# A change to a kernel

A Trainium2 kernel in raw Bass. Each change is traced through the code before it is run; then its result is given, and at the end why.

## The inputs

From the reference program:

~~~python
D_MODEL = 1024
BATCH = 1
SEQ = 512
DEPTH = 1
DEC_BATCH = 1
DEC_SEQ = 256
PAST_LEN = 128
D_MIX = D_MODEL
ATTN_WIDTH = D_MIX // 2
POOL_WIDTH = D_MIX - ATTN_WIDTH
V_HEAD_DIM = 128
MLA_HEADS = ATTN_WIDTH // V_HEAD_DIM
QK_NOPE_DIM = 128
QK_ROPE_DIM = 64
QK_DIM = QK_NOPE_DIM + QK_ROPE_DIM
Q_LORA_RANK = 384
KV_LORA_RANK = 256
ROPE_THETA = 10000.0
Q_BLOCK = 128
POOL_WINDOWS = (2, 4, 8, 16)
N_POOL_GROUPS = len(POOL_WINDOWS)
POOL_CH = POOL_WIDTH // N_POOL_GROUPS
IN_WIDTH = Q_LORA_RANK + KV_LORA_RANK + QK_ROPE_DIM + POOL_WIDTH
N_GROUPS = 4
EXPERTS_PER_GROUP = 8
N_EXPERTS = N_GROUPS * EXPERTS_PER_GROUP
TOP_K = 2
EXPERT_HIDDEN = 256
EPS = 1e-6
kernel_name = "hymba_mla_pool_hmoe_encoder"
_drawn_inputs = setup_inputs
def setup_inputs(seed: int = 0) -> dict:
    key = jax.random.key(seed)
    ks = jax.random.split(key, 22)
    f32 = jnp.float32
    def nrm(k, shape, fan_in):
        return jax.random.normal(k, shape, f32) * (fan_in ** -0.5)
    def gain(k, shape):
        return 1.0 + 0.1 * jax.random.normal(k, shape, f32)
    return {
        "x_prompt": jax.random.normal(ks[0], (BATCH, SEQ, D_MODEL), f32),
        "x_sample": jax.random.normal(ks[1], (DEC_BATCH, DEC_SEQ, D_MODEL), f32),
        "g_attn_norm": gain(ks[2], (DEPTH, D_MODEL)),
        "w_in": nrm(ks[3], (DEPTH, D_MODEL, IN_WIDTH), D_MODEL),
        "g_q_lat": gain(ks[4], (DEPTH, Q_LORA_RANK)),
        "g_kv_lat": gain(ks[5], (DEPTH, KV_LORA_RANK)),
        "w_uq": nrm(ks[6], (DEPTH, Q_LORA_RANK, MLA_HEADS * QK_DIM), Q_LORA_RANK),
        "w_ukv": nrm(ks[7], (DEPTH, KV_LORA_RANK, MLA_HEADS * (QK_NOPE_DIM + V_HEAD_DIM)), KV_LORA_RANK),
        "g_q_head": gain(ks[8], (DEPTH, QK_DIM)),
        "g_k_head": gain(ks[9], (DEPTH, QK_DIM)),
        "w_pool": nrm(ks[10], (DEPTH, N_POOL_GROUPS, POOL_CH, POOL_CH), POOL_CH),
        "pool_scale": gain(ks[11], (DEPTH, POOL_WIDTH)),
        "w_out": nrm(ks[12], (DEPTH, D_MIX, D_MODEL), D_MIX),
        "g_ffn_norm": gain(ks[13], (DEPTH, D_MODEL)),
        "w_group_router": nrm(ks[14], (DEPTH, D_MODEL, N_GROUPS), D_MODEL),
        "b_group_router": 0.01 * jax.random.normal(ks[15], (DEPTH, N_GROUPS), f32),
        "w_expert_router": nrm(ks[16], (DEPTH, D_MODEL, N_EXPERTS), D_MODEL),
        "b_expert_router": 0.01 * jax.random.normal(ks[17], (DEPTH, N_EXPERTS), f32),
        "w_gate": nrm(ks[18], (DEPTH, N_EXPERTS, D_MODEL, EXPERT_HIDDEN), D_MODEL),
        "w_up": nrm(ks[19], (DEPTH, N_EXPERTS, D_MODEL, EXPERT_HIDDEN), D_MODEL),
        "w_down": nrm(ks[20], (DEPTH, N_EXPERTS, EXPERT_HIDDEN, D_MODEL), EXPERT_HIDDEN),
    }
def setup_inputs(seed=0):
    import zlib
    import numpy as np
    out = dict(_drawn_inputs(seed))
    spreads = {}
    factors = {'g_q_lat': 3.152,
     'g_q_head': 3.731,
     'g_k_head': 3.481,
     'b_group_router': 46.914,
     'b_expert_router': 4.928}
    for name, (base, spread) in spreads.items():
        noise = np.random.default_rng([zlib.crc32(name.encode()), seed]).standard_normal(out[name].shape)
        drawn = base * np.exp(spread * noise) if base else spread * noise
        out[name] = __import__('jax').numpy.asarray(drawn.astype(out[name].dtype))
    for name, factor in factors.items():
        out[name] = (out[name] * factor).astype(out[name].dtype)
    return out
~~~

## The kernel

This version passes the check below. Parts that the changes do not touch are left out, as marked.

~~~python
from contextlib import ExitStack
import numpy as np
import concourse.bass as bass
from concourse import mybir
from concourse.alu_op_type import AluOpType as ALU
F32 = mybir.dt.float32
F32R = mybir.dt.float32r
BF16 = mybir.dt.bfloat16
I32 = mybir.dt.int32
U32 = mybir.dt.uint32
ACT = mybir.ActivationFunctionType
AX = mybir.AxisListType
P = 128
D = 1024
KD = D // P
SEQS = (512, 256)
T = sum(SEQS)
NT = T // P
FIRST = (0, SEQS[0] // P)
TILES = tuple(s // P for s in SEQS)
H = 4
DN, DR, DV = 128, 64, 128
DQK = DN + DR
RQ, RKV = 384, 256
KQ, KKV = RQ // P, RKV // P
NU = 512
NG, GC = 4, 128
# ... lines 28 to 31 left out
EG, EPG = 4, 8
E = EG * EPG
FH = 256
LANE = 64
PAIRS = E // 2
PASSES = T // LANE
# ... lines 38 to 40 left out
SCALE = float(DQK) ** -0.5
BIG = 1e30
C_ID, C_LTRI, C_IOTA = 0, P, 2 * P
# ... lines 44 to 46 left out
def host_constants():
# ... lines 48 to 56 left out
    rope = np.concatenate([cos, sin, cos, sin], -1).astype(np.float32)
# ... lines 58 to 68 left out
        for kind in range(3):
# ... lines 70 to 73 left out
    tokens = (np.arange(P)[:, None] + P * np.arange(NT)[None, :]).astype(np.int32)
    slots = np.broadcast_to((T + np.arange(2 * LANE))[None, :, None], (PASSES, 2 * LANE, PAIRS))
    slots = np.ascontiguousarray(slots.reshape(-1, 1).astype(np.int32))
    zeros = np.zeros((P, D), np.float32)
# ... lines 78 to 84 stand in the diff
        def sem(name):
            return ctx.enter_context(nc.semaphore(name))
        def region(size, *groups):
            got = []
            for group in groups:
                with ExitStack() as one:
                    used = 0
                    for name, shape, dt in group:
                        got.append(one.enter_context(nc.sbuf_tensor(name, shape, dt)))
                        used += (int(np.prod(shape[1:])) * (2 if dt == BF16 else 4) + 31) // 32 * 32
                    assert used <= size, (group[0][0], used, size)
            hold = group[0][0] + "_region"
# ... lines 97 to 110 stand in the diff
            W_BYTES,
            [("expert_w1", [P, 2, 3, 2 * D], F32)],
# ... lines 113 to 115 left out
        (qT, kT, w_in_hi, o_hi, pool_hi, w_out_hi, pool_lo0, w2, xT, s_act, hid, hT) = region(
            2 * H * T * 4 + KD * IN_W * 4,
            [("qT", [P, H, T], F32), ("kT", [P, H, T], F32), ("w_in_hi", [P, KD, IN_W], F32R)],
            [("o_hi", [P, H, T], F32R), ("pool_hi", [P, NG, T], F32R), ("w_out_hi", [P, KD, D], F32R),
# ... lines 120 to 134 stand in the diff
            [("w_uq_hi", [P, KQ, H * DQK], F32R), ("w_ukv_sb", [P, KKV, H * (DN + DV)], F32),
             ("x_sb", [P, 2, D], F32), ("aT_hi", [P, KD, P], F32R),
# ... lines 137 to 154 left out
        V_ATTN, V_Q, V_KV, V_NOPE, V_POOL = 0, KD, KD + KQ, KD + KQ + KKV, KD + KQ + KKV + 2
        ps = ctx.enter_context(nc.psum_tensor("ps", [P, 8, 512], F32))
        ident = consts[:, C_ID:C_ID + P]
# ... lines 158 to 162 left out
        gains_in, setup_dram = sem("gains_in"), sem("setup_dram")
# ... lines 164 to 167 left out
        x_res_in, g_ffn_in = sem("x_res_in"), sem("g_ffn_in")
# ... lines 169 to 185 left out
        s_ready, row_max, neg_max, exp_done, recip_done, p_done, p_tr = (
            sem(n) for n in ("s_ready", "row_max", "neg_max", "exp_done", "recip_done", "p_done", "p_tr"))
# ... lines 188 to 194 stand in the diff
        wts_done, val_done, slot_a_done, slot_b_done, slot_mm = (
# ... lines 196 to 202 stand in the diff
                self.o = o
                self.gathered = [sem(f"{prefix}gathered{b}") for b in range(3 if o == 0 else 1)]
                self.x_tr, self.x_act, self.x_dve = sem(prefix + "x_tr"), sem(prefix + "x_act"), sem(prefix + "x_dve")
                self.gu_mm, self.silu_done = sem(prefix + "gu_mm"), sem(prefix + "silu_done")
                self.gate_done, self.hid_done = sem(prefix + "gate_done"), sem(prefix + "hid_done")
                self.h_tr, self.hT_done, self.y_mm = sem(prefix + "h_tr"), sem(prefix + "hT_done"), sem(prefix + "y_mm")
                self.y_act, self.y_dve, self.added = sem(prefix + "y_act"), sem(prefix + "y_dve"), sem(prefix + "added")
        main, over = PassSignals("main_", 0), PassSignals("more_", 1)
# ... lines 211 to 222 left out
        def load_pair(sp, j, b, parts=range(6)):
            for n in parts:
                what, lane = n // 2, n % 2
                if n >= 3:
                    sp.wait_ge(part_in[n - 3], 16 * (j + 1))
                elif not (isinstance(j, int) and j == 0):
                    sp.wait_ge(part_in[n + 3], 16 * j)
                name, k = ("w_gate", "w_up", "w_down")[what], 2 if what == 2 else KD
                src = a[name][0, bass.ds(PAIRS * lane + j, 1)].rearrange("e (p k) f -> p (e k f)", k=k)
                sp.dma_start(weights[b][:, lane, what, :], src).then_inc(part_in[n], 16)
# ... lines 233 to 261 left out
        def pT_copy(eng, m, u):
# ... lines 263 to 267 left out
            dst = pT[:, u, 0:TILES[s], qt * P:(qt + 1) * P]
            src = ps[:, 4 + u, 0:SEQS[s]].rearrange("p (c t) -> p c t", c=TILES[s])
# ... lines 270 to 276 left out
        def o_copy(eng, m, u):
            eng.wait_ge(pv_done, 2 * last_of_head.index(m) + u + 1)
            place, n, h = o_place(m)
            if u == 0:
                eng.activation(o_hi[:, h, place], ps[:, 6, 0:n], ACT.Copy).then_inc(o_act, 1)
            else:
                eng.tensor_copy(o_hi[:, h + 1, place], ps[:, 7, 0:n]).then_inc(o_dve, 1)
        def o_split(dve, m):
            g = last_of_head.index(m)
            place, n, h = o_place(m)
            for u, high_done in ((1, o_dve), (0, o_act)):
# ... lines 288 to 294 stand in the diff
            def load_x(i):
                sp.dma_start(x_sb[:, i % 2, :], x_dram(i)).then_inc(x_in[i % 2], 16)
            load_x(0)
            sp.dma_start(consts[:, :], a["consts"]).then_inc(consts_in, 16)
            for k in range(KD):
                sp.dma_start(w_in_raw[:, k, :], a["w_in"][0, k * P:(k + 1) * P, :]).then_inc(w_row_in[k], 16)
# ... lines 301 to 313 stand in the diff
                small += [(g_rope[:, 2 * n, :], g.partition_broadcast(P)),
                          (g_rope[:, 2 * n + 1, 0:half], g[:, half:DR].partition_broadcast(P)),
                          (g_rope[:, 2 * n + 1, half:DR], g[:, 0:half].partition_broadcast(P))]
            with nc.allow_non_contiguous_dma(reason="a few hundred short rows"):
# ... lines 318 to 326 stand in the diff
                load_x(i)
            sp.wait_ge(kv_mm, NT)
# ... lines 329 to 337 left out
            for k in range(KD):
                if k >= 3:
                    sp.wait_ge(w_out_lo_done, k - 2)
# ... lines 341 to 379 stand in the diff
            sp.reg_mov(more, 0)
            def refill(j, b):
                todo = sp.value_load(counts_i[0:1, 3, bass.ds(j - 3, 1)], min_val=0, max_val=PASSES - 1)
                sp.reg_add(more, more, todo)
                passes = sp.snap(more)
                def used(kind):
                    sp.wait_ge(kind(main), j - 2)
                    sp.wait_ge(kind(over), passes)
# ... lines 388 to 397 left out
        def _(pe):
            def x_transposes(i):
# ... lines 400 to 403 left out
                for k in range(KD):
                    mm = pe.transpose(ps[:, k // 4, (k % 4) * P:(k % 4 + 1) * P], x_sb[:, i % 2, k * P:(k + 1) * P], ident)
                    if k % 4 == 3:
                        mm.then_inc(x_tr, 1)
            def split_product(dst, ks, l_hi, l_lo, r_hi, r_lo, first=True, last=True, lo_ready=None):
# ... lines 409 to 413 left out
                for k in ks:
                    mm = pe.matmul(dst, l_lo(k), r_hi(k), start=False, stop=(last and k == ks[-1]))
# ... lines 416 to 605 left out
            def out_part(i, n, pool_part):
# ... lines 607 to 616 left out
                mm = split_product(dst, range(H, KD), lambda k: pool_hi[:, k - H, t],
# ... lines 618 to 620 left out
            def h_transposes(i, half):
# ... lines 622 to 624 left out
                for k in range(4):
                    c = half * 512 + k * P
                    mm = pe.transpose(ps[:, 4, k * P:(k + 1) * P], h_sb[:, i % 2, c:c + P], ident)
                mm.then_inc(a2_tr, 1)
            def logits(i, half):
# ... lines 630 to 635 left out
                for k in range(4 * half, 4 * half + 4):
                    mm = pe.matmul(ps[:, 7, 0:EG + E], a2T[:, k, :], w_router[:, k, :], start=(k == 0), stop=(k == KD - 1))
                if half == 1:
                    mm.then_inc(lg_mm, 1)
            def ranks(i):
                pe.wait_ge(mask_done, i + 1)
                if i >= 1:
                    pe.wait_ge(pos_done, i)
                pe.matmul(ps[:, 6, 0:E], ones_bf, m_sum[:, 0, :], start=True, stop=False)
# ... lines 645 to 653 stand in the diff
                out_part(i, 0, False)
# ... lines 655 to 672 left out
            slots(NT - 1)
            pe.wait_ge(pos_done, NT)
            pe.matmul(ps[:, 6, 128:128 + E], ones_bf, m_sum[:, 0, :], start=True, stop=True).then_inc(total_mm, 1)
            pe.wait_ge(counts_done, 1)
# ... lines 677 to 684 stand in the diff
                pe.wait_ge(q.x_dve, n + 1)
                for g in range(2):
                    if q is main:
                        for lane in range(2):
                            pe.wait_ge(part_in[2 * g + lane], 16 * (n + 1))
                    for k in range(KD):
                        for lane in range(2):
                            r = slice(lane * LANE, (lane + 1) * LANE)
                            mm = pe.matmul(ps[r, 2, g * FH:(g + 1) * FH], xT[:, q.o, k, r], w_gu(b, lane, k, g),
                                           start=(k == 0), stop=(k == KD - 1))
                mm.then_inc(q.gu_mm, 1)
            def hidden_transposes(q, n):
                pe.wait_ge(q.hid_done, n + 1)
                for k in range(2):
                    mm = pe.transpose(ps[:, 3, k * P:(k + 1) * P], hid[:, q.o, k, :], ident)
                mm.then_inc(q.h_tr, 1)
            def down(q, b, n):
                pe.wait_ge(q.hT_done, n + 1)
                for half in range(2):
                    for k in range(2):
                        for lane in range(2):
                            r = slice(lane * LANE, (lane + 1) * LANE)
                            mm = pe.matmul(ps[r, 4 + half, :], hT[:, q.o, k, r], w_dn(b, lane, k, half),
# ... lines 708 to 733 left out
        def _(act):
# ... lines 735 to 767 left out
            for i in range(NT):
                S = stats[:, i, :]
# ... lines 770 to 814 left out
            for m, (s, hp, qt) in enumerate(units):
                n = SEQS[s]
                for u in range(2):
# ... lines 818 to 821 left out
                    act.activation(p_sb[:, w % 4, 0:n], ps[:, 2 * (m % 2) + u, 0:n], ACT.Exp, bias=a_stat[:, w % 4, 1:2],
                                   scale=SCALE, accum_out=a_stat[:, w % 4, 2:3]).then_inc(exp_done, 1)
# ... lines 824 to 840 left out
            def route_exps(i):
                act.wait_ge(exp_in, 2 * i + 1)
                if i >= 1:
                    act.wait_ge(wts_done, i)
                act.activation(route_f[:, 160:164], route_f[:, 128:132], ACT.Exp, bias=route_f[:, 176:177],
                               accum_out=route_f[:, 177:178]).then_inc(route_exp, 1)
                act.wait_ge(exp_in, 2 * i + 2)
                act.activation(route_f[:, 179:180], route_f[:, 178:179], ACT.Exp).then_inc(route_exp, 1)
            def square_h(i, half):
                act.wait_ge(h_done, 2 * i + half + 1)
                if i >= 1:
                    act.wait_ge(h_rstd, i)
                act.activation(h_junk[:, half * 512:(half + 1) * 512], h_sb[:, i % 2, half * 512:(half + 1) * 512], ACT.Square,
                               scale=1.0 / 32.0, accum_out=route_f[:, 400 + half:401 + half]).then_inc(h_sq, 1)
            def hT_out(i, half):
                act.wait_ge(a2_tr, 2 * i + half + 1)
                if i >= 1:
# ... lines 858 to 877 stand in the diff
                    route_exps(i - 1)
                hT_out(i, 0)
# ... lines 880 to 918 stand in the diff
            run_pairs(act, pair)
        @block.vector
        def _(dve):
            steps = {"rope": 0, "route": 0}
            def link(kind, signal, ins):
                steps[kind] += 1
                ins.then_inc(signal, 1)
                dve.wait_ge(signal, steps[kind])
# ... lines 927 to 957 left out
                link("rope", rope_step, dve.tensor_tensor(t[:, 1, :, half:DR], x[:, :, 0:half], hi, ALU.mult))
# ... lines 959 to 969 left out
            for i in range(NT):
                S = stats[:, i, :]
                pt = i - FIRST[0 if i < FIRST[1] else 1]
                cT_copy(i)
                if i == 0:
# ... lines 975 to 979 left out
                    dve.wait_ge(gains_in, 16 * N_GAINS)
                    for n in range(4):
# ... lines 982 to 987 stand in the diff
                    aT_low(i + 1)
                if i >= 1:
                    dve.wait_ge(r_tr, i)
                    dve.tensor_copy(rT[:, :, (i - 1) * P:i * P], ps[:, 7, :].rearrange("p (n t) -> p n t", n=4)).then_inc(rT_done, 1)
# ... lines 992 to 999 left out
                dve.tensor_tensor(q_x[:, :, :].rearrange("t (b h) w -> t b h w", b=2), q[:, :, :, DN:],
                                  r.to_broadcast([P, 2, 2, DR]), ALU.mult).then_inc(qx_done, 1)
# ... lines 1002 to 1060 left out
                                             scalar=gains[:, V_POOL + g:V_POOL + g + 1], in1=pool_hi[:, g, place].bitcast(F32),
                                             op0=ALU.mult, op1=ALU.subtract).then_inc(mix_done, 1)
            RF = route_f
            dve.wait_ge(d_mm, NG)
            dve.memset(RF[:, 128:136], -3e38).then_inc(bf_set, 1)
            dve.wait_ge(g_ffn_in, 48)
            def residual(i, n):
                if n == 0:
# ... lines 1069 to 1087 stand in the diff
                dve.wait_ge(lg_mm, i + 1)
                dve.wait_ge(h_rstd, i + 1)
# ... lines 1090 to 1107 left out
                step(dve.max(RF[:, 144:152], RF[:, 192:192 + E]))
                dve.tensor_tensor(RF[:, 178:179], RF[:, 145:146], RF[:, 144:145], ALU.subtract).then_inc(exp_in, 1)
                step(dve.max_index(route_u[:, 8:16], RF[:, 144:152], RF[:, 192:192 + E]))
                step(dve.tensor_copy(RF[:, 182:184], route_u[:, 8:10]))
# ... lines 1112 to 1118 stand in the diff
                dve.tensor_scalar(RF[:, 188:189], RF[:, 182:183], float(PAIRS), float(LANE), ALU.is_ge, ALU.mult)
                step(dve.tensor_scalar(RF[:, 189:190], RF[:, 182:183], float(PAIRS), float(LANE * PAIRS - PAIRS), ALU.is_ge, ALU.mult))
            def route_weights(i):
# ... lines 1122 to 1134 stand in the diff
                dve.wait_ge(mask_done, i + 1)
                rank = ps[:, 6, 0:E]
                for c in range(2):
                    ins = dve.tensor_tensor_reduce(out=RF[:, 320 + E * c:320 + E * (c + 1)], in0=RF[:, 224 + E * c:224 + E * (c + 1)],
# ... lines 1139 to 1146 left out
                if i >= 1:
                    dve.wait_ge(slot_mm, i)
# ... lines 1149 to 1161 left out
            for i in range(NT):
# ... lines 1163 to 1166 left out
                residual(i, 1)
                if i >= 1:
# ... lines 1169 to 1176 stand in the diff
            table_place(NT - 1)
            dve.wait_ge(slot_mm, NT)
            for lane in range(2):
                r = slice(lane * LANE, (lane + 1) * LANE)
                dve.tensor_scalar(idx_all[r, 0:PAIRS], ps[r, 5, PAIRS * lane:PAIRS * (lane + 1)], spare_row[r], None,
                                  ALU.add).then_inc(idx_done, 1)
# ... lines 1183 to 1189 stand in the diff
            c = RF[0:1, 224:224 + E]
            link("route", route_step, dve.tensor_copy(c, ps[0:1, 6, 128:128 + E]))
            cp = c.rearrange("t (l j) -> t l j", l=2)
            link("route", route_step, dve.tensor_tensor(RF[0:1, 256:256 + PAIRS], cp[:, 0, :], cp[:, 1, :], ALU.max))
            link("route", route_step, dve.tensor_scalar(RF[0:1, 288:288 + PAIRS], RF[0:1, 256:256 + PAIRS], -1.0, 0.0, ALU.add, ALU.max))
            link("route", route_step, dve.tensor_copy(counts_i[0:1, 0, :], RF[0:1, 288:288 + PAIRS]))
            dve.tensor_scalar(counts_i[0:1, 3, :], counts_i[0:1, 0, :], 6, None, ALU.arith_shift_right).then_inc(counts_done, 1)
            dve.wait_ge(counts_done, 1)
            dve.wait_ge(idx_done, 5)
# ... lines 1199 to 1216 stand in the diff
                dve.wait_ge(q.h_tr, n + 1)
                dve.tensor_copy(hT[:, q.o, :, :], ps[:, 3, 0:FH].rearrange("p (k t) -> p k t", k=2)).then_inc(q.hT_done, 1)
            def y_copy(q, n, buf):
                dve.wait_ge(q.y_mm, n + 1)
                y_free(dve, q, n)
                dve.tensor_copy(y_sb[:, buf, 512:1024], ps[:, 5, :]).then_inc(q.y_dve, 1)
# ... lines 1223 to 1243 left out
        def _(pool):
            steps = [0]
            def step(ins):
# ... lines 1247 to 1252 stand in the diff
            def x_part(i):
                S = stats[:, i, :]
# ... lines 1255 to 1259 left out
            for i in range(NT):
                S = stats[:, i, :]
# ... lines 1262 to 1280 left out
            for k in range(KD):
                pool.wait_ge(w_out_hi_done, k + 1)
# ... lines 1283 to 1288 stand in the diff
                    pool.indirect_dma_start(
                        out=slot_table, out_offset=bass.IndirectOffsetOnAxis(ap=idx_pos[:, i, c:c + 1], axis=0),
                        in_=tok_ids[:, i:i + 1], in_offset=None).then_inc(slots_stored, 16)
            def h_part(i):
                pool.wait_ge(h_sq, 2 * (i + 1))
                step(pool.tensor_scalar(route_f[:, 402:403], route_f[:, 400:401], EPS, route_f[:, 401:402], ALU.add, ALU.add))
                pool.tensor_tensor(route_f[:, 404 + i:405 + i], route_f[:, 402:403], neg_half[:, 0:1], ALU.pow).then_inc(h_rstd, 1)
            for i in range(NT):
# ... lines 1297 to 1312 stand in the diff
            def more_gathers():
                gather(more_rows[:, :], table, idx_now[:, 6:7], over.gathered[0])
                gather(more_gate[:, :], gate_table, idx_now[:, 6:7], over.gathered[0])
# ... lines 1316 to 1319 left out
            def set_idx(col, j):
                pool.tensor_copy(idx_now[:, col:col + 1], idx_all[:, bass.ds(j, 1)]).then_inc(idx_set, 1)
# ... lines 1322 to 1328 left out
            def more_gather(j, p):
                src = slot_table.rearrange("(a s j) c -> a s (j c)", s=2 * LANE, j=PAIRS)
# ... lines 1331 to 1351 left out
            def pair(j, i, b, last):
# ... lines 1353 to 1372 left out
                if not last:
                    first_more_gather(j + 1)
            def add_count(j):
# ... lines 1376 to 1381 stand in the diff
            pool.wait_ge(counts_done, 1)
            pool.wait_ge(gates_stored, 16 * NT)
# ... lines 1384 to 1386 left out
            pool.wait_ge(main.added, 16 * PAIRS)
            pool.wait_ge(main.gathered[PAIRS % 3], 16 * (PAIRS // 3 + 1))
# ... lines 1389 to 1407 left out
~~~

## The check

Each version is built for the chip and then run in the instruction-level simulator with its race detector on. The run must end, and the outputs must be finite and agree with the reference within bounds. A version can fail by a data race, a semaphore race, a deadlock, NaN or inf, wrong values, a read of memory that it has not written, or a refusal by the build. The simulator fills memory that was never written with NaN and refuses most reads of bytes that still belong to an earlier tile. The race detector takes semaphore waits and drains, with what follows from them, as order. Queue order serves between TensorE's matmuls and transposes, except in the row-tile case below; on another engine it does not order a compute instruction's write after an earlier compute instruction's read, whatever the distance. It also counts as data races, when nothing orders them, two engines on one PSUM bank and 32-partition quadrant, reads included; two matmuls from different row tiles of one tiling mode into one bank and quadrant; and two Pool instructions in which different Q7 cores both read or both write the same 16 partitions, the cores being counted from each operand's start partition. A wait on an engine's compute instruction covers its earlier compute instructions. Most reads of SBUF or PSUM bytes last written under another tensor's name are refused, padding included.

## Change 1, to the kernel above

~~~diff
--- before.py
+++ after.py
@@ -78,7 +78,7 @@
     return {"consts": c, "rope": rope, "band": band.reshape(P, -1), "tokens": tokens, "slots": slots, "zeros": zeros}
 def build(nc, a, out):
     table = nc.dram_tensor("token_rows", [T, D], F32, kind="Internal").ap()
-    gate_table = nc.dram_tensor("token_gates", [T, E], F32, kind="Internal").ap()
+    gate_table = nc.dram_tensor("token_gates", [T, E + 1], F32, kind="Internal").ap()
     slot_table = nc.dram_tensor("slot_tokens", [PASSES * BLOCK, 1], I32, kind="Internal").ap()
     ctx = ExitStack()
     with ctx:
@@ -97,14 +97,15 @@
             ctx.enter_context(nc.sbuf_tensor(hold, [P, size // 4], F32))
             return got
         (consts, bf_consts, gains, tok_ids, neg_half, idx_pos, counts_i, m_sum, w_router, g_router,
-         idx_all, idx_more, idx_now, gate_all, gate, gate_rows) = region(
-            4448,
+         idx_all, idx_more, idx_now, gate_all, gate, gate_rows, g_x) = region(
+            4608,
             [("consts_sb", [P, C_W], F32), ("bf_consts", [P, 2, P], BF16), ("gains", [P, N_VEC], F32),
              ("tok_ids", [P, NT], I32), ("neg_half", [P, 8], F32),
              ("idx_pos", [P, NT, 2], I32), ("counts_i", [1, 4, PAIRS], I32), ("m_sum", [P, 2, E], BF16),
              ("w_router", [P, KD, EG + E], F32), ("g_router", [P, KD], F32),
              ("idx_all", [P, PAIRS + 1], I32), ("idx_more", [P, PAIRS], I32), ("idx_now", [P, 7], I32),
-             ("gate_all", [P, PAIRS], F32), ("gate", [P, 4], F32), ("gate_rows", [P, 2, E], F32)])
+             ("gate_all", [P, PAIRS, 2], F32), ("gate", [P, 4, 2], F32), ("gate_rows", [P, 2, E + 1], F32),
+             ("g_x", [P, KD], F32)])
         ATT_FLOATS = 12 * 512 + 2 * T + NG * 3 * BANDW + NG * GC + 16
         W_BYTES = 2 * (2 * KD * FH + 2 * D) * 4
         (w1, w_in_raw, w_uq_raw, w_in_lo, w_uq_lo, q_x, w_out_lo, o_lo, w_out_raw0) = region(
@@ -120,15 +121,15 @@
              ("pool_lo0", [P, 2, T], F32R)],
             [("expert_w2", [P, 2, 3, 2 * D], F32), ("xT", [P, 2, KD, P], F32), ("s_act", [P, 2, FH], F32),
              ("hid", [P, 2, 2, P], F32), ("hT", [P, 2, 2, P], F32)])
-        (rT, v_sb, u_sb, x_res, h_sb, rows, a2T, g_ffn, route_f, route_u, route_i, h_junk, r_bias, slot_a, slot_b,
+        (rT, v_sb, u_sb, x_res, h_sb, a2T, route_f, route_u, route_i, h_junk, r_bias, slot_a, slot_b,
          g_rows, more_rows, more_gate, y_sb) = region(
             3 * H * T * 4,
             [("rT", [P, 4, T], F32), ("v_sb", [P, NT, H * DV], F32), ("u_sb", [P, NT, NU], F32)],
-            [("x_res", [P, D], F32), ("h_sb", [P, 2, D], F32), ("rows", [P, 2, D], F32),
-             ("a2T", [P, KD, P], F32), ("g_ffn", [P, D], F32), ("route_f", [P, 420], F32),
+            [("x_res", [P, D], F32), ("h_sb", [P, 2, D], F32),
+             ("a2T", [P, KD, P], F32), ("route_f", [P, 420], F32),
              ("route_u", [P, 24], U32), ("route_i", [P, 2, 2], I32), ("h_junk", [P, D], F32), ("r_bias", [P, EG + E], F32),
-             ("slot_a", [P, 2, P], F32), ("slot_b", [P, 2, 2 * E], F32)],
-            [("g_rows", [P, 3, D], F32), ("more_rows", [P, D], F32), ("more_gate", [P, E], F32), ("y_sb", [P, 4, D], F32)])
+             ("slot_a", [P, 2, P], F32), ("slot_b", [P, 2, 3, E], F32)],
+            [("g_rows", [P, 3, D], F32), ("more_rows", [P, D], F32), ("more_gate", [P, E + 1], F32), ("y_sb", [P, 4, D], F32)])
         (w_uq_hi, w_ukv, x_sb, aT_hi, aT_lo, cn, cT_hi, cT_lo, cT_kv, junk, q_n, q_r, k_n, k_raw, k_r, rope_t, rope_k,
          rope_tab, stats, p_sb, pT, dT, band, w_pool, a_stat, w_out_raw1, w_out_raw2, _, pool_lo2, w0) = region(
             57472,
@@ -188,7 +189,7 @@
         pT_act, pT_dve = sem("pT_act"), sem("pT_dve")
         pv_done, o_act, o_dve, o_lo_done = sem("pv_done"), sem("o_act"), sem("o_dve"), sem("o_lo_done")
         d_mm, dT_done, mix_mm, mix_done = sem("d_mm"), sem("dT_done"), sem("mix_mm"), sem("mix_done")
-        o_mm, h_done, h_sq, h_rstd, a2_done = (sem(n) for n in ("o_mm", "h_done", "h_sq", "h_rstd", "a2_done"))
+        o_mm, h_done, h_sq, h_rstd = (sem(n) for n in ("o_mm", "h_done", "h_sq", "h_rstd"))
         a2_tr, a2T_done, lg_mm, lg_bias = (sem(n) for n in ("a2_tr", "a2T_done", "lg_mm", "lg_bias"))
         route_step, route_exp, exp_in = (sem(n) for n in ("route_step", "route_exp", "exp_in"))
         mask_done, rank_mm, pos_done, gates_done = (sem(n) for n in ("mask_done", "rank_mm", "pos_done", "gates_done"))
@@ -196,7 +197,7 @@
             sem(n) for n in ("wts_done", "val_done", "slot_a_done", "slot_b_done", "slot_mm"))
         h_stored, rows_stored, gates_stored, slots_stored = (
             sem(n) for n in ("h_stored", "rows_stored", "gates_stored", "slots_stored"))
-        total_mm, counts_done, last_scaled = sem("total_mm"), sem("counts_done"), sem("last_scaled")
+        total_mm, counts_done, router_in = sem("total_mm"), sem("counts_done"), sem("router_in")
         idx_done, idx_rest_in, idx_set = sem("idx_done"), sem("idx_rest_in"), sem("idx_set")
         class PassSignals:
             def __init__(self, prefix, o):
@@ -288,7 +289,8 @@
                 dve.wait_ge(high_done, g + 1)
                 dve.tensor_tensor(o_lo[:, h + u, place], ps[:, 6 + u, 0:n], o_hi[:, h + u, place].bitcast(F32),
                                   ALU.subtract).then_inc(o_lo_done, 1)
-        N_GAINS = 11
+        N_GAINS = 7
+        N_ROUTER = 5
         block = ctx.enter_context(nc.Block())
         @block.sync
         def _(sp):
@@ -301,13 +303,7 @@
             load_x(1)
             sp.dma_start(w_uq_raw[:, :, :], a["w_uq"][0].rearrange("(k p) n -> p k n", k=KQ)).then_inc(w_uq_in, 16)
             sp.dma_start(w_ukv[:, :, :], a["w_ukv"][0].rearrange("(k p) n -> p k n", k=KKV)).then_inc(w_ukv_in, 16)
-            small = [
-                (rope_tab[:, :, :, :].rearrange("p n t r -> p (n t r)"), a["rope"]),
-                (tok_ids[:, :], a["tokens"]),
-                (w_router[:, :, 0:EG], a["w_group_router"][0].rearrange("(k p) n -> p k n", k=KD)),
-                (w_router[:, :, EG:], a["w_expert_router"][0].rearrange("(k p) n -> p k n", k=KD)),
-                (g_router[:, :], a["g_ffn_norm"][0].rearrange("(k p) -> p k", k=KD)),
-            ]
+            small = [(rope_tab[:, :, :, :].rearrange("p n t r -> p (n t r)"), a["rope"])]
             half = DR // 2
             for n, name in enumerate(("g_q_head", "g_k_head")):
                 g = a[name][0:1, DN:DQK]
@@ -318,9 +314,6 @@
                 for dst, src in small:
                     sp.dma_start(dst, src).then_inc(gains_in, 16)
             assert len(small) == N_GAINS
-            sp.dma_start(slot_table.rearrange("(a b) c -> a (b c)", a=P),
-                         a["slots"].rearrange("(a b) c -> a (b c)", a=P)).then_inc(setup_dram, 16)
-            sp.dma_start(out[T:T + P, :], a["zeros"]).then_inc(setup_dram, 16)
             for i in range(2, NT):
                 sp.wait_ge(x_sq, i - 1)
                 sp.wait_ge(x_tr, 2 * (i - 1))
@@ -341,39 +334,18 @@
                 sp.dma_start(w_out_raw[k % 3][:, :], a["w_out"][0, k * P:(k + 1) * P, :]).then_inc(w_row_in[k], 16)
             sp.wait_ge(d_mm, NG)
             sp.dma_start(x_res[:, :], x_dram(0)).then_inc(x_res_in, 16)
-            sp.dma_start(g_ffn[:, :], a["g_ffn_norm"].partition_broadcast(P)).then_inc(g_ffn_in, 16)
             sp.dma_start(r_bias[:, 0:EG], a["b_group_router"].partition_broadcast(P)).then_inc(g_ffn_in, 16)
             sp.dma_start(r_bias[:, EG:], a["b_expert_router"].partition_broadcast(P)).then_inc(g_ffn_in, 16)
             sp.wait_ge(mix_mm, NG)
             sp.wait_ge(dT_done, 2 * NG)
             sp.wait_ge(w_out_lo_done, KD)
             load_pair(sp, 0, 0)
-            def store_rows(i):
-                sp.wait_ge(a2_done, i + 1)
-                if i >= 1:
-                    sp.wait_ge(rows_stored, 16 * i)
-                sp.dma_start(table[i * P:(i + 1) * P, :], rows[:, i % 2, :]).then_inc(rows_stored, 16)
-            def store_gates(i):
-                sp.wait_ge(gates_done, i + 1)
-                if i >= 1:
-                    sp.wait_ge(gates_stored, 16 * i)
-                sp.dma_start(gate_table[i * P:(i + 1) * P, :], gate_rows[:, i % 2, :]).then_inc(gates_stored, 16)
             for i in range(NT):
                 sp.wait_ge(h_done, 2 * (i + 1))
                 sp.dma_start(out[i * P:(i + 1) * P, :], h_sb[:, i % 2, :]).then_inc(h_stored, 16)
                 if i + 1 < NT:
                     sp.dma_start(x_res[:, :], x_dram(i + 1)).then_inc(x_res_in, 16)
-                else:
-                    load_pair(sp, 1, 1, range(2))
-                if i >= 1:
-                    store_rows(i - 1)
-                if i >= 2:
-                    store_gates(i - 2)
-            store_rows(NT - 1)
-            store_gates(NT - 2)
-            store_gates(NT - 1)
-            sp.wait_ge(main.gathered[0], 16)
-            load_pair(sp, 1, 1, range(2, 6))
+            load_pair(sp, 1, 1)
             load_pair(sp, 2, 2)
             sp.wait_ge(counts_done, 1)
             more = sp.alloc_register("more_total")
@@ -645,9 +617,9 @@
                 pe.matmul(ps[:, 6, 0:E], ltri_bf, m_sum[:, 1, :], start=False, stop=True).then_inc(rank_mm, 1)
             def slots(i):
                 pe.wait_ge(slot_a_done, i + 1)
-                pe.wait_ge(slot_b_done, 2 * (i + 1))
+                pe.wait_ge(slot_b_done, 3 * (i + 1))
                 for c in range(2):
-                    mm = pe.matmul(ps[:, 5, 0:2 * E], slot_a[:, c, :], slot_b[:, c, :], start=(i == 0 and c == 0),
+                    mm = pe.matmul(ps[:, 5, 0:3 * E], slot_a[:, c, :], slot_b[:, c, :, :].rearrange("t n e -> t (n e)"), start=(i == 0 and c == 0),
                                    stop=(i == NT - 1 and c == 1))
                 mm.then_inc(slot_mm, 1)
             for i in range(NT):
@@ -677,8 +649,9 @@
             def gather_transposes(q, src, landed, uses):
                 pe.wait_ge(landed, 16 * uses)
                 banks = 0 if q is main else 6
+                blocks = src.rearrange("t (p k) -> t k p", k=KD)
                 for k in range(KD):
-                    mm = pe.transpose(ps[:, banks + k // 4, (k % 4) * P:(k % 4 + 1) * P], src[:, k * P:(k + 1) * P], ident)
+                    mm = pe.transpose(ps[:, banks + k // 4, (k % 4) * P:(k % 4 + 1) * P], blocks[:, k, :], ident)
                 mm.then_inc(q.x_tr, 1)
             def gate_up(q, b, n):
                 pe.wait_ge(q.x_act, n + 1)
@@ -858,20 +831,30 @@
                     act.wait_ge(lg_mm, i)
                 act.activation(a2T[:, 4 * half:4 * half + 4, :], ps[:, 4, :].rearrange("p (k t) -> p k t", k=4),
                                ACT.Copy).then_inc(a2T_done, 1)
+            def store_row(i):
+                if i >= 1:
+                    act.wait_ge(rows_stored, 16 * i)
+                act.dma_start(table[i * P:(i + 1) * P, :], h_sb[:, i % 2, :]).then_inc(rows_stored, 16)
+            def store_gates(i):
+                act.wait_ge(gates_done, i + 1)
+                if i >= 1:
+                    act.wait_ge(gates_stored, 16 * i)
+                act.dma_start(gate_table[i * P:(i + 1) * P, :], gate_rows[:, i % 2, :]).then_inc(gates_stored, 16)
+            def slot_part(i, n, col):
+                for c in range(2):
+                    ins = act.activation(slot_b[:, c, n, :], route_f[:, 224 + E * c:224 + E * (c + 1)], ACT.Copy,
+                                         scale=route_f[:, col(c):col(c) + 1])
+                ins.then_inc(slot_b_done, 1)
             def slot_gates(i):
+                act.wait_ge(mask_done, i + 1)
+                if i >= 1:
+                    act.wait_ge(slot_mm, i)
+                slot_part(i, 2, lambda c: 404 + i)
                 act.wait_ge(wts_done, i + 1)
-                if i >= 1:
-                    act.wait_ge(slot_mm, i)
-                for c in range(2):
-                    ins = act.activation(slot_b[:, c, E:2 * E], route_f[:, 224 + E * c:224 + E * (c + 1)], ACT.Copy,
-                                         scale=route_f[:, 185 + c:186 + c])
-                ins.then_inc(slot_b_done, 1)
+                slot_part(i, 1, lambda c: 410 + c)
             def slot_values(i):
                 act.wait_ge(val_done, i + 1)
-                for c in range(2):
-                    ins = act.activation(slot_b[:, c, 0:E], route_f[:, 224 + E * c:224 + E * (c + 1)], ACT.Copy,
-                                         scale=route_f[:, 396 + c:397 + c])
-                ins.then_inc(slot_b_done, 1)
+                slot_part(i, 0, lambda c: 396 + c)
             for i in range(NT):
                 square_h(i, 0)
                 if i >= 1:
@@ -880,39 +863,40 @@
                 if i >= 1:
                     slot_gates(i - 1)
                 square_h(i, 1)
+                store_row(i)
                 hT_out(i, 1)
                 if i >= 1:
                     slot_values(i - 1)
+                    store_gates(i - 1)
             last = NT - 1
-            act.wait_ge(h_rstd, NT)
-            act.wait_ge(h_sq, 2 * NT)
-            act.activation(h_junk[:, :].rearrange("t (k p) -> t p k", k=KD),
-                           h_sb[:, last % 2, :].rearrange("t (p k) -> t p k", k=KD), ACT.Copy,
-                           scale=route_f[:, 404 + last:405 + last]).then_inc(last_scaled, 1)
             route_exps(last)
             slot_gates(last)
             slot_values(last)
+            store_gates(last)
             act.wait_ge(counts_done, 1)
             def x_copy(q, n):
                 act.wait_ge(q.x_tr, n + 1)
                 bank = 0 if q is main else 6
-                act.activation(xT[:, q.o, 0:4, :], ps[:, bank, :].rearrange("p (k t) -> p k t", k=4), ACT.Copy).then_inc(q.x_act, 1)
-            def silu(q, n):
+                for k in range(4):
+                    ins = act.activation(xT[:, q.o, k, :], ps[:, bank, k * P:(k + 1) * P], ACT.Copy, scale=g_x[:, k:k + 1])
+                ins.then_inc(q.x_act, 1)
+            def silu(q, n, g):
                 act.wait_ge(q.gu_mm, n + 1)
-                act.activation(s_act[:, q.o, :], ps[:, 2, 0:FH], ACT.Silu).then_inc(q.silu_done, 1)
+                act.wait_ge(q.gate_done, (n + 1) if q is main else 3 * (n + 1))
+                act.activation(s_act[:, q.o, :], ps[:, 2, 0:FH], ACT.Silu, scale=gate[:, g, 1:2]).then_inc(q.silu_done, 1)
             def y_copy(q, n, buf):
                 act.wait_ge(q.y_mm, n + 1)
                 y_free(act, q, n)
                 act.activation(y_sb[:, buf, 0:512], ps[:, 4, :], ACT.Copy).then_inc(q.y_act, 1)
             more_passes = passes_counter(act)
             def pair(j, i, b, last):
-                silu(main, j)
+                silu(main, j, b)
                 if not last:
                     x_copy(main, j + 1)
                 y_copy(main, j, b)
                 def again(n, p):
                     x_copy(over, n)
-                    silu(over, n)
+                    silu(over, n, 3)
                     y_copy(over, n, 3)
                 more_passes(j, again)
             x_copy(main, 0)
@@ -982,6 +966,8 @@
                         dve.tensor_tensor(rope_tab[:, n, :, :], rope_tab[:, n, :, :],
                                           g_rope[:, n, :].unsqueeze(1).to_broadcast([P, 4, DR]), ALU.mult).then_inc(tables_set, 1)
                     dve.wait_ge(tables_set, 4)
+                if i == 1:
+                    dve.wait_ge(router_in, 16 * N_ROUTER)
                     dve.tensor_tensor(w_router[:, :, :], w_router[:, :, :],
                                       g_router[:, :].unsqueeze(2).to_broadcast([P, KD, EG + E]), ALU.mult).then_inc(tables_set, 1)
                 if 1 <= i < NT - 1:
@@ -1069,19 +1055,12 @@
                     dve.wait_ge(x_res_in, 16 * (i + 1))
                     if i >= 2:
                         dve.wait_ge(h_stored, 16 * (i - 1))
-                        dve.wait_ge(a2_done, i - 1)
+                        dve.wait_ge(rows_stored, 16 * (i - 1))
                         dve.wait_ge(h_sq, 2 * (i - 1))
                         dve.wait_ge(a2_tr, 2 * (i - 1))
                 dve.wait_ge(o_mm, 2 * i + n + 1)
                 dve.tensor_tensor(h_sb[:, i % 2, n * 512:(n + 1) * 512], ps[:, 2 * (i % 2) + n, :], x_res[:, n * 512:(n + 1) * 512],
                                   ALU.add).then_inc(h_done, 1)
-            def second_norm(i):
-                dve.wait_ge(h_rstd, i + 1)
-                if i >= 2:
-                    dve.wait_ge(rows_stored, 16 * (i - 1))
-                dve.scalar_tensor_tensor(out=rows[:, i % 2, 0:D].rearrange("t (k p) -> t p k", k=KD),
-                                         in0=h_sb[:, i % 2, :].rearrange("t (p k) -> t p k", k=KD), scalar=route_f[:, 404 + i:405 + i],
-                                         in1=g_ffn[:, :].rearrange("t (p k) -> t p k", k=KD), op0=ALU.mult, op1=ALU.mult).then_inc(a2_done, 1)
             def step(ins):
                 link("route", route_step, ins)
             def route(i):
@@ -1112,7 +1091,7 @@
                 if i >= 1:
                     dve.wait_ge(rank_mm, i)
                     dve.wait_ge(pos_done, i)
-                    dve.wait_ge(slot_b_done, 2 * i)
+                    dve.wait_ge(slot_b_done, 3 * i)
                 dve.tensor_scalar(RF[:, 224:224 + E], iota, RF[:, 182:183], None, ALU.is_equal)
                 step(dve.tensor_scalar(RF[:, 256:256 + E], iota, RF[:, 183:184], None, ALU.is_equal))
                 dve.tensor_tensor(m_sum[:, 1, :], RF[:, 224:224 + E], RF[:, 256:256 + E], ALU.add).then_inc(mask_done, 1)
@@ -1122,13 +1101,15 @@
                 dve.wait_ge(route_exp, 2 * (i + 1))
                 step(dve.tensor_scalar(RF[:, 184:185], RF[:, 179:180], 1.0, RF[:, 177:178], ALU.add, ALU.mult))
                 step(dve.reciprocal(RF[:, 185:186], RF[:, 184:185]))
-                dve.tensor_tensor(RF[:, 186:187], RF[:, 185:186], RF[:, 179:180], ALU.mult).then_inc(wts_done, 1)
+                step(dve.tensor_tensor(RF[:, 410:411], RF[:, 185:186], RF[:, 404 + i:405 + i], ALU.mult))
+                dve.tensor_tensor(RF[:, 411:412], RF[:, 410:411], RF[:, 179:180], ALU.mult).then_inc(wts_done, 1)
             def gate_row(i):
                 dve.wait_ge(wts_done, i + 1)
                 if i >= 2:
                     dve.wait_ge(gates_stored, 16 * (i - 1))
-                step(dve.tensor_scalar(RF[:, 288:288 + E], RF[:, 256:256 + E], RF[:, 186:187], None, ALU.mult))
-                dve.scalar_tensor_tensor(out=gate_rows[:, i % 2, :], in0=RF[:, 224:224 + E], scalar=RF[:, 185:186],
+                dve.tensor_copy(gate_rows[:, i % 2, E:], RF[:, 404 + i:405 + i])
+                step(dve.tensor_scalar(RF[:, 288:288 + E], RF[:, 256:256 + E], RF[:, 411:412], None, ALU.mult))
+                dve.scalar_tensor_tensor(out=gate_rows[:, i % 2, 0:E], in0=RF[:, 224:224 + E], scalar=RF[:, 410:411],
                                          in1=RF[:, 288:288 + E], op0=ALU.mult, op1=ALU.add).then_inc(gates_done, 1)
             def slot_of(i):
                 dve.wait_ge(rank_mm, i + 1)
@@ -1169,8 +1150,6 @@
                     slot_of(i - 1)
                     table_place(i - 1)
                     gate_row(i - 1)
-                if i + 1 < NT:
-                    second_norm(i)
             route(NT - 1)
             route_weights(NT - 1)
             slot_of(NT - 1)
@@ -1183,7 +1162,8 @@
             dve.tensor_copy(idx_all[:, PAIRS:], spare_row).then_inc(idx_done, 1)
             for lane in range(2):
                 r = slice(lane * LANE, (lane + 1) * LANE)
-                dve.tensor_copy(gate_all[r, :], ps[r, 5, E + PAIRS * lane:E + PAIRS * (lane + 1)]).then_inc(idx_done, 1)
+                dve.tensor_copy(gate_all[r, :, :].rearrange("t j n -> t n j"),
+                                ps[r, 5, E:3 * E].rearrange("t (n e) -> t n e", n=2)[:, :, PAIRS * lane:PAIRS * (lane + 1)]).then_inc(idx_done, 1)
             gate_row(NT - 1)
             dve.wait_ge(total_mm, 1)
             dve.wait_ge(gates_done, NT)
@@ -1199,18 +1179,20 @@
             def x_copy(q, n):
                 dve.wait_ge(q.x_tr, n + 1)
                 bank = 1 if q is main else 7
-                dve.tensor_copy(xT[:, q.o, 4:8, :], ps[:, bank, :].rearrange("p (k t) -> p k t", k=4)).then_inc(q.x_dve, 1)
+                dve.tensor_tensor(xT[:, q.o, 4:8, :], ps[:, bank, :].rearrange("p (k t) -> p k t", k=4),
+                                  g_x[:, 4:8].unsqueeze(2).to_broadcast([P, 4, P]), ALU.mult).then_inc(q.x_dve, 1)
             def gates(j, g):
-                dve.tensor_copy(gate[:, g:g + 1], gate_all[:, bass.ds(j, 1)]).then_inc(main.gate_done, 1)
+                dve.tensor_copy(gate[:, g:g + 1, :], gate_all[:, bass.ds(j, 1), :]).then_inc(main.gate_done, 1)
             def more_gates(j):
                 for lane in range(2):
                     r = slice(lane * LANE, (lane + 1) * LANE)
-                    dve.tensor_copy(gate[r, 3:4], more_gate[r, bass.ds(j + PAIRS * lane, 1)]).then_inc(over.gate_done, 1)
+                    dve.tensor_copy(gate[r, 3, 0:1], more_gate[r, bass.ds(j + PAIRS * lane, 1)]).then_inc(over.gate_done, 1)
+                dve.tensor_copy(gate[:, 3, 1:2], more_gate[:, E:]).then_inc(over.gate_done, 1)
             def hidden(q, n, g):
                 dve.wait_ge(q.silu_done, n + 1)
-                dve.wait_ge(q.gate_done, (n + 1) if q is main else 2 * (n + 1))
+                dve.wait_ge(q.gate_done, (n + 1) if q is main else 3 * (n + 1))
                 dve.scalar_tensor_tensor(out=hid[:, q.o, :, :].rearrange("t k p -> t p k"),
-                                         in0=s_act[:, q.o, :].rearrange("t (p k) -> t p k", k=2), scalar=gate[:, g:g + 1],
+                                         in0=s_act[:, q.o, :].rearrange("t (p k) -> t p k", k=2), scalar=gate[:, g, 0:1],
                                          in1=ps[:, 2, FH:2 * FH].rearrange("t (p k) -> t p k", k=2),
                                          op0=ALU.mult, op1=ALU.mult).then_inc(q.hid_done, 1)
             def hT_copy(q, n):
@@ -1247,6 +1229,16 @@
                 steps[0] += 1
                 ins.then_inc(stat_step, 1)
                 pool.wait_ge(stat_step, steps[0])
+            with nc.allow_non_contiguous_dma(reason="short rows"):
+                for dst, src in ((tok_ids[:, :], a["tokens"]),
+                                 (w_router[:, :, 0:EG], a["w_group_router"][0].rearrange("(k p) n -> p k n", k=KD)),
+                                 (w_router[:, :, EG:], a["w_expert_router"][0].rearrange("(k p) n -> p k n", k=KD)),
+                                 (g_router[:, :], a["g_ffn_norm"][0].rearrange("(k p) -> p k", k=KD)),
+                                 (g_x[:, :], a["g_ffn_norm"][0].rearrange("(p k) -> p k", k=KD))):
+                    pool.dma_start(dst, src).then_inc(router_in, 16)
+            pool.dma_start(slot_table.rearrange("(a b) c -> a (b c)", a=P),
+                           a["slots"].rearrange("(a b) c -> a (b c)", a=P)).then_inc(setup_dram, 16)
+            pool.dma_start(out[T:T + P, :], a["zeros"]).then_inc(setup_dram, 16)
             step(pool.memset(neg_half[:, :], -0.5))
             def power(dst, src, n):
                 return pool.tensor_tensor(dst, src, neg_half[:, 0:n], ALU.pow)
@@ -1283,6 +1275,7 @@
                 pool.tensor_tensor(w_out_lo[:, k, :], w_out_raw[k % 3][:, :], w_out_hi[:, k, :].bitcast(F32),
                                    ALU.subtract).then_inc(w_out_lo_done, 1)
             pool.wait_ge(setup_dram, 32)
+            pool.wait_ge(router_in, 16 * N_ROUTER)
             def fill_slots(i):
                 pool.wait_ge(pos_done, i + 1)
                 for c in range(2):
@@ -1297,16 +1290,9 @@
                 h_part(i)
                 if i >= 2:
                     fill_slots(i - 2)
-            last = NT - 1
-            pool.wait_ge(last_scaled, 1)
-            pool.wait_ge(rows_stored, 16 * (last - 1))
-            pool.tensor_tensor(rows[:, last % 2, :].rearrange("t (k p) -> t k p", k=KD),
-                               h_junk[:, :].rearrange("t (k p) -> t k p", k=KD),
-                               g_ffn[:, :].rearrange("t (p k) -> t k p", k=KD), ALU.mult).then_inc(a2_done, 1)
             fill_slots(NT - 2)
             pool.wait_ge(idx_done, 3)
             pool.wait_ge(rows_stored, 16 * NT)
-            pool.wait_ge(h_stored, 16 * NT)
             def gather(dst, src, idx, done):
                 pool.indirect_dma_start(out=dst, out_offset=None, in_=src, in_offset=bass.IndirectOffsetOnAxis(ap=idx, axis=0),
                                         bounds_check=T - 1, oob_is_err=False).then_inc(done, 16)
@@ -1376,6 +1362,7 @@
                 return 2 * PAIRS - 1 if isinstance(j, int) and j == PAIRS - 1 else 2 * j + 2
             gather(g_rows[:, 0, :], table, idx_all[:, 0:1], main.gathered[0])
             gather(g_rows[:, 1, :], table, idx_all[:, 1:2], main.gathered[1])
+            pool.wait_ge(h_stored, 16 * NT)
             fill_slots(NT - 1)
             pool.wait_ge(slots_stored, 2 * NT * 16)
             pool.dma_start(idx_more[:, :], slot_table[BLOCK:2 * BLOCK, :].rearrange("(s j) c -> s (j c)", j=PAIRS)).then_inc(idx_rest_in, 16)
~~~

### Trace

1. The hunks in order.
   - `gate_table` becomes [T, 33].
   - The persistent region goes to 4608: `g_x` is new, and `gate_all`, `gate` and `gate_rows` are wider.
   - The fourth region loses `rows` and `g_ffn`, and `slot_b` becomes [P, 2, 3, E].
   - `a2_done` and `last_scaled` go; `router_in` comes. `N_GAINS` is 7 and `N_ROUTER` is 5.
   - SP loses the small router loads, the setup DMAs, the `g_ffn` load and the table stores. `load_pair(sp, 1, 1)` is whole.
   - PE: `slots` takes 3*E columns of bank 5, and the gather transposes read stride 8.
   - ACT: `store_row`, `store_gates`, `slot_part`, a gain scale in `x_copy` and an rstd scale in `silu`.
   - DVE: the `w_router` multiply moves to i == 1, `second_norm` goes, and columns 410 and 411 come into use. Gates come in pairs, and `x_copy` multiplies.
   - Pool: eager loads, no last-tile norm, and the `h_stored` wait moves below two gathers.

2. Space. The persistent growth is 32 (`g_x`) + 64 (`gate_all`) + 0 (`gate`, padded) + 32 (`gate_rows`) = 128 bytes. 4448 + 128 = 4576, within 4608. The five visible regions total 4608 + 49152 + 63488 + 36864 + 57472 = 211584, against about 208 KiB, which the Trainium skill's SBUF page gives as usable. The fourth region's second group is 4096+8192+4096+1696+96+32+4096+160+1024+768 = 24256, and its third is 12288+4096+160+16384 = 32928. Both fit in 36864. Allocations in left-out lines cannot be summed; the growth is only 160 bytes.

3. Small loads. `small` holds 1 + 2*3 = 7 entries, equal to `N_GAINS`. Pool issues five DMAs on `router_in`, and DVE waits 80 at i == 1 before `w_router` is multiplied. ACT reads `g_x` only after `counts_done`, which DVE increments after that wait. Closed.

4. `g_ffn_in`. The passing code issued three DMAs on it: `g_ffn[:, :]`, `r_bias[:, 0:EG]` and `r_bias[:, EG:]`, or 48 in all. The diff deletes `sp.dma_start(g_ffn[:, :], a["g_ffn_norm"].partition_broadcast(P)).then_inc(g_ffn_in, 16)`. Two remain, so the semaphore ends at 32. Which line waits on it, and was it changed? DVE has `dve.wait_ge(g_ffn_in, 48)` just before `def residual(i, n)`. The nearest hunk, `@@ -1069,19`, begins inside `residual`, below it. The hunk before it, `@@ -982,6`, ends far above. The wait therefore still asks for 48.

5. Could another increment supply the missing 16? SP lines 341 to 379 stand entirely in the diff and hold only the two `r_bias` loads. The new Pool and ACT DMAs increment `router_in`, `setup_dram`, `rows_stored` and `gates_stored`. In the passing code 48 equals exactly the three printed loads, and every added line is printed; none adds to `g_ffn_in`. An unseen fourth increment in the old code would have let the old wait pass with one load unfinished, and nothing printed suggests one. DVE stops at this wait.

6. What follows from the stop. `residual(0, 0)` is never issued, so `h_done` stays 0. SP stands at `sp.wait_ge(h_done, 2)` for i = 0, after `load_pair(sp, 0, 0)`. ACT stands at `square_h(0, 0)` on `h_done` 1. Pool's `h_part(0)` stands at `h_sq` 2. No engine can raise the count, because SP's two DMAs on `g_ffn_in` were already issued.

7. Arithmetic of the deferred norm. The rstd is applied as the scale of `silu` and through columns 410 and 411 for the up product. `blocks[:, k, :]` picks features p*8+k, and `g_x` is loaded by `(p k) -> p k`, so gains match features. In bank 5, columns E:2E are gates and 2E:3E are rstd, which agrees with the `gate_all` copy. The math closes.

8. Gate ordering. ACT's `silu` waits on `gate_done`. `hidden` waits on the same semaphore on DVE, which itself runs `gates`, so the copy precedes it. The over pass has three increments per pass and both printed waits use 3*(n+1). Any wait in Pool's left-out gather lines cannot be judged.

9. ACT stores. `store_row(i)` follows `square_h(i, 1)`, which waited for `h_done` 2i+2. `store_gates(i-1)` waits for DVE's `gate_row(i-1)`, whose inputs ACT has already supplied by `slot_values(i-1)`. For i = 5, `residual` waits `rows_stored` 64, covering tiles 0 to 3. The stores are serialised by ACT's own waits. Closed.

10. Moved wait. `g_rows[:, 1, :]` is at bytes 4096 to 8191 of its region past the first 4096, the place of `h_sb[:, 0, :]`. SP's output store of tile 4 reads that slot. The gather is issued before Pool's `h_stored` wait of 96, and `residual(5, 0)` waits only for 64. Is tile 4's store covered otherwise? DVE's `x_res_in` wait of 96 concerns a later DMA of the same SP queue. The Trainium skill's DMA page says completion is not FIFO per issuing engine, so on the chip this is a possible race. How the detector counts it is not settled by the printed lines, and it lies after the stop in step 6.

11. Ranking. The unmet `g_ffn_in` wait comes before the first `residual`, on every schedule. The gather over `h_sb` slot 0 is only possible and cannot be reached. The forecast is a hang: DVE waits for 48 on a semaphore that ends at 32, and SP, ACT and Pool then wait behind it.

Verdict before the run: it deadlocks (chance of passing: 3 in 100).

### Result

The version deadlocked.

~~~text
DeadlockException: Deadlock detected!
simulate(): machine quiescent with 51 timeline(s) still parked — deadlock:
  core 0 I-124: parked on SemWait { wait: SyncWait { sync_type: semaphore, id: 192, ant_name: Some("h_done"), wait_mode: sem_ge_imm, wait_value: Some(2), wait_reg: None }, receive_overhead_ns: 0 }
  core 0 I-1547: parked on SemWait { wait: SyncWait { sync_type: semaphore, id: 192, ant_name: Some("h_done"), wait_mode: sem_ge_imm, wait_value: Some(1), wait_reg: None }, receive_overhead_ns: 29 }
~~~

## Trying a fix

Step 4 found this: the `g_ffn` load is gone, so two `r_bias` loads bring `g_ffn_in` to 32 against DVE's wait for 48. The parked waits on `h_done`, 2 and 1, are SP's in step 6 and PE's in `h_transposes(0, 0)`. Lowering the count still covers both loads.

~~~diff
--- before.py
+++ after.py
@@ -1050,5 +1050,5 @@
             dve.wait_ge(d_mm, NG)
             dve.memset(RF[:, 128:136], -3e38).then_inc(bf_set, 1)
-            dve.wait_ge(g_ffn_in, 48)
+            dve.wait_ge(g_ffn_in, 32)
             def residual(i, n):
                 if n == 0:
~~~

Two loads of 16 meet the wait for 32, and only when both have landed, so `r_bias` stays guarded and `residual(0, 0)` can run. The gather over `h_sb` slot 0 becomes reachable. SP's tile 5 `x_res` load follows tile 4's output store; on shared rings its writes come after that store's reads, and DVE waits for `x_res_in` 96, so that overlap is likely ordered. Left-out waits remain a smaller risk. Chance of passing: 76 in 100.

The patched version passed the check.

The pass confirms that the two `r_bias` loads meet the lowered wait and that the hang is gone. The patch cures the fault and gives up nothing: `r_bias` is still guarded in full, and the change keeps its form. That the store and the load use the same rings, and that the left-out waits suffice, is inferred; the pass proves neither for a chip, where the patched version was not run.

## Why change 1 failed

The deciding rule comes from the code: a wait must not exceed the sum of the increments that can reach its semaphore. Before the change, three loads supplied exactly the count that DVE asks for. The Trainium skill's page on debugging hangs names an unsatisfiable semaphore wait as a usual cause, so a chip would hang too (not run).

The trace in hindsight. The forecast of a hang was right. Step 4 decided it with the count, step 5 ruled out another source, and step 6 predicted SP's printed wait.

Step 10 went too far towards a race. What matters there is tile 4's output store reading `h_sb` slot 0, not the end of its write. Within one ring a later packet's write comes after an earlier packet's read. The `x_res` load of tile 5 follows that store on SP, and both move 128 rows of one size, so they likely use the same rings alike. DVE waits for `x_res_in` 96 before `residual(5, 0)`, and Pool's gather follows through `idx_done`. That completion is not FIFO, as step 10 says, does not undo this order.

The patched version keeps those lines, and the check accepted them. Step 8 left open the gather waits that are not printed; the pass settles those for the check only.

To carry over. When a change removes an instruction that increments a semaphore, add up the remaining increments and compare the sum with every wait on that semaphore, including waits on other engines outside the diff's hunks.
